# A change to a kernel

A Trainium2 kernel in Tile. Each change is traced through the code before it is run; then its result is given, and at the end why.

## The inputs

From the reference program:

~~~python
D_MODEL = 1024
BATCH = 1
SEQ = 256
DEPTH = 1
CTX_LEN = 256
GRID_W = 64
HEAD_DIM = 64
GQA_HEADS = 8
GQA_KV_HEADS = 2
GQA_GROUP = GQA_HEADS // GQA_KV_HEADS
DIFF_HEADS = 4
DIFF_V_DIM = 2 * HEAD_DIM
MIX_WIDTH = GQA_HEADS * HEAD_DIM + DIFF_HEADS * DIFF_V_DIM
A_Q_COLS = GQA_HEADS * HEAD_DIM
A_KV_COLS = GQA_KV_HEADS * HEAD_DIM
B_QK_COLS = DIFF_HEADS * 2 * HEAD_DIM
B_V_COLS = DIFF_HEADS * DIFF_V_DIM
QKV_COLS = A_Q_COLS + 2 * A_KV_COLS + 2 * B_QK_COLS + B_V_COLS
Q_BLOCK = 128
ROPE_THETA = 10000.0
N_EXPERTS = 32
TOP_K = 4
D_FF = D_MODEL
SWIGLU_ALPHA = 1.702
SWIGLU_LIMIT = 7.0
EXPERT_BLOCK = 128
N_MOD = 6
EPS = 1e-6
DEPTH_2 = 2
N_MIXERS = 2
N_RET = (DEPTH_2 + 1) // 2
N_S5 = DEPTH_2 // 2
RET_HEADS = 4
RET_DK = D_MODEL // RET_HEADS
RET_DV = 2 * RET_DK
RET_QK = RET_HEADS * RET_DK
RET_V = RET_HEADS * RET_DV
RET_PROJ = 2 * RET_QK + 2 * RET_V
RET_CHUNK = 128
ROPE_BASE = 10000.0
S5_GROUP = 16
S5_GROUPS = D_MODEL // S5_GROUP
S5_STATE = 64
def setup_inputs(seed=0):
    out = dict(first_inputs(seed))
    for name, value in second_inputs(seed + 1).items():
        if name != "x":
            out[name + "_2"] = value
    return out
def setup_inputs(seed=0):
    import zlib
    import numpy as np
    out = dict(_drawn_inputs(seed))
    spreads = {}
    factors = {'g_attn': 3.538,
     'gqa_q_norm': 8.0,
     'gqa_k_norm': 8.0,
     'b_router': 3.978,
     'b_in': 8.0,
     'b_out': 8.0,
     's5_lam_re_2': 64.0,
     's5_log_dt_2': 16.211,
     's5_b_re_2': 25.743,
     's5_b_im_2': 24.979,
     's5_c_re_2': 23.706,
     's5_c_im_2': 28.024,
     'ffn_conv_b_2': 5.172,
     'final_norm_g_2': 7.944,
     'diff_subln': 3.825,
     's5_lam_im_2': 5.839}
    for name, (base, spread) in spreads.items():
        noise = np.random.default_rng([zlib.crc32(name.encode()), seed]).standard_normal(out[name].shape)
        drawn = base * np.exp(spread * noise) if base else spread * noise
        out[name] = __import__('jax').numpy.asarray(drawn.astype(out[name].dtype))
    for name, factor in factors.items():
        out[name] = (out[name] * factor).astype(out[name].dtype)
    return out
~~~

## The kernel

This version passes the check below. Parts that the changes do not touch are left out, as marked.

~~~python
from contextlib import ExitStack
import concourse.bass as bass
import concourse.tile as tile
from concourse import mybir
from concourse._compat import with_exitstack
from concourse.masks import make_identity
F32 = mybir.dt.float32
F32R = mybir.dt.float32r
I32 = mybir.dt.int32
U32 = mybir.dt.uint32
ACTF = mybir.ActivationFunctionType
ALU = mybir.AluOpType
AX = mybir.AxisListType
PSUM = bass.MemoryType.PSUM
EPS = 1e-6
# ... lines 16 to 21 stand in the diff
WHOLE_UP = (2, 6, 10, 14)
WHOLE_DOWN = (2, 6)
FIXED = 2
WIDE = 4
SLOTS = 64
S5W = 2816
INV2PI = 0.15915494309189535
MAGIC = 12582912.0
TWOPI = (6.28125, 0.0019352435488253832, 6.363125e-08)
HALFPI = 1.5707963267948966
PI_IN = 3.1415925
PV = {}
def bc(ap, dim, n):
    a = list(ap.ap)
    a.insert(dim, [0, n])
    return bass.AP(tensor=ap.tensor, offset=ap.offset, ap=a)
class Ctx:
    pass
class Stream:
    def __init__(self, nc, pool, n, width):
        self.nc, self.pool, self.n, self.width = nc, pool, n, width
        self.sources, self.tiles, self.more, self.once = [], {}, None, {}
        self.issued = self.at = 0
        self.held = {}
    def add(self, srcs):
        self.sources += srcs
    def extend(self, pool, n, last):
        self.more = (pool, n, self.issued, last)
    def issue(self, done):
        while self.issued < len(self.sources):
            i, pool, n = self.issued, self.pool, self.n
            if i in self.once:
                self.load(self.once.pop(i)())
                continue
            if self.more and self.more[2] <= i < self.more[3] and (i - self.more[2]) % (self.n + self.more[1]) >= self.n:
                pool, n = self.more[:2]
            held = self.held.setdefault(id(pool), [])
            if len(held) >= n and held[-n] >= done:
                break
            held.append(i)
            self.load(pool.tile([128, self.width], F32, tag="w", name="w"))
    def load(self, t):
        src = self.sources[self.issued]
        if callable(src):
            src = src()
        self.nc.sync.dma_start(out=t, in_=src)
        self.tiles[self.issued] = t
        self.issued += 1
    def get(self):
        self.issue(self.at)
        self.at += 1
        return self.tiles.pop(self.at - 1)
class Parts:
# ... lines 75 to 99 left out
def rsqrt(nc, pool, ss, n, scale, tag, e=None):
# ... lines 101 to 108 left out
    for _ in range(3):
# ... lines 110 to 123 left out
class Columns:
# ... lines 125 to 127 left out
    def step(self, bank=None):
        g = self.g
        v = g.nc.vector
        blk, h = divmod(self.n % 4, 2)
        if self.n % 4 == 0:
            self.acc = self.pool.tile([128, 1024], F32, tag="acc2", name="acc2")
        dst = self.acc[:, blk * 512:(blk + 1) * 512]
        for k in range(4):
            if k % 2 == 0:
                w = g.wa.get()
            cc = self.cond[:, h * 4 + k:h * 4 + k + 1]
            wk = w[:, k % 2 * 512:(k % 2 + 1) * 512]
            if h == 0 and k == 0:
                v.tensor_scalar(out=dst, in0=wk, scalar1=cc, scalar2=None, op0=ALU.mult)
            else:
                v.scalar_tensor_tensor(out=dst, in0=wk, scalar=cc, in1=dst, op0=ALU.mult, op1=ALU.add)
        self.n += 1
        if self.n % 4 == 0:
            grp = self.n // 4 - 1
            b = bank()
            for m in range(8):
                g.nc.tensor.matmul(out=b[:, m:m + 1], lhsT=self.acc[:, m * 128:(m + 1) * 128], rhs=g.ones[:, :1], start=True, stop=True)
            o = self.out[:, grp * 8:grp * 8 + 8]
            v.tensor_tensor(out=o, in0=b[:, :8], in1=self.bias[:, grp * 8:grp * 8 + 8], op=ALU.add)
            if grp in self.scales:
                v.tensor_scalar(out=o, in0=o, scalar1=1.0, scalar2=None, op0=ALU.add)
# ... lines 154 to 186 left out
def attention_block(tc, g):
    nc, A, ws = tc.nc, g.A, g.ws
    v, s, pe = nc.vector, nc.scalar, nc.tensor
    xT1 = g.xT1
    with ExitStack() as es:
        g.wa.pool = es.enter_context(tc.tile_pool(name="wada", bufs=NADA, side="right"))
# ... lines 193 to 217 left out
        e = c1.tile([128, 16], F32, name="ce")
        s.activation(out=e, in_=cv, func=ACTF.Exp, scale=-1.0)
        v.tensor_scalar(out=e, in0=e, scalar1=1.0, scalar2=None, op0=ALU.add)
        v.reciprocal(out=e, in_=e)
        v.tensor_tensor(out=cs.rearrange("p j k -> p (j k)"), in0=cv, in1=e, op=ALU.mult)
        pt = bank("pt")
        for b4 in range(4):
            pm = bank("pm")
            for h in range(2):
                w = g.w1.get()
                for k in range(4):
                    pe.matmul(out=pm[:2, :], lhsT=cs[:, :, h * 4 + k], rhs=w[:, k * 512:(k + 1) * 512],
                              start=(h == 0 and k == 0), stop=(h == 1 and k == 3))
            row = pl.tile([2, 512], F32, tag="row", name="row")
            s.copy(out=row, in_=pm[:2, :])
            for j in range(4):
                m = b4 * 4 + j
                pe.transpose(out=pt[:, 2 * m:2 * m + 2], in_=row[:, j * 128:(j + 1) * 128], identity=g.ident[:2, :2])
        mod = c1.tile([128, 16, 2], F32, name="mod")
        v.tensor_tensor(out=mod, in0=pt[:, :32].rearrange("p (m j) -> p m j", j=2),
                        in1=bc(g.pv("b_ada")[:, :16], 2, 2), op=ALU.add)
        v.tensor_scalar(out=mod[:, 8:], in0=mod[:, 8:], scalar1=1.0, scalar2=None, op0=ALU.add)
        v.tensor_tensor(out=mod[:, 8:], in0=mod[:, 8:], in1=bc(g.pv("g_attn"), 2, 2), op=ALU.mult)
        xT = px.tile([128, 8, 512], F32, name="xT")
        ss = c1.tile([128, 4], F32, name="ss")
        toks = [xr[:, 0], xr[:, 1], ct[:, 0], ct[:, 1]]
        for i, t in enumerate(toks):
            s.activation(out=xT[:, 2 * i:2 * i + 2].rearrange("p a b -> p (a b)"), in_=t, func=ACTF.Square, accum_out=ss[:, i:i + 1])
        rs = rsqrt(nc, c1, ss, 4, 1.0 / 1024, "r0")
        dg = px.tile([128, 4, 128], F32, name="dg")
        for i in range(4):
            v.tensor_scalar(out=dg[:, i], in0=g.ident, scalar1=rs[:, i:i + 1], scalar2=None, op0=ALU.mult)
        for k in range(8):
            b = bank()
            for i in range(4):
                pe.matmul(out=b[:, i * 128:(i + 1) * 128], lhsT=toks[i][:, k * 128:(k + 1) * 128], rhs=dg[:, i], start=True, stop=True)
            s.copy(out=xT[:, k], in_=b)
        for k in range(0, 8, 2):
            b = bank()
            for j in range(4):
                pe.transpose(out=b[:, j * 128:(j + 1) * 128], in_=xr[:, j % 2, (k + j // 2) * 128:(k + j // 2 + 1) * 128], identity=g.ident)
            s.copy(out=xT1[:, k:k + 2], in_=b.rearrange("p (k t) -> p k t", k=2))
        hh = g.hw.tile([128, 8, 512], F32R, tag="h", name="hh")
        hl = g.hw.tile([128, 8, 512], F32R, tag="h", name="hl")
        for k in range(8):
            for j in range(2):
                sl = slice(j * 256, (j + 1) * 256)
                s.activation(out=hh[:, k, sl], in_=xT[:, k, sl], func=ACTF.Identity,
                             scale=mod[:, 8 + k, j:j + 1], bias=mod[:, k, j:j + 1])
                v.tensor_scalar(out=xT[:, k, sl], in0=xT[:, k, sl], scalar1=mod[:, 8 + k, j:j + 1],
                                scalar2=mod[:, k, j:j + 1], op0=ALU.mult, op1=ALU.add)
            v.tensor_tensor(out=hl[:, k], in0=xT[:, k], in1=hh[:, k].bitcast(F32), op=ALU.subtract)
        es_x.close()
# ... lines 271 to 279 stand in the diff
        pa = es_a.enter_context(tc.tile_pool(name="pa", bufs=1))
        tp = es_a.enter_context(tc.tile_pool(name="tp", bufs=2))
        vt = pa.tile([128, 4, 640], F32, name="vt")
        kaT = pa.tile([128, 512], F32, name="kaT")
        kbT = pa.tile([128, 4, 512], F32, name="kbT")
        qT = pa.tile([128, 8, 256], F32, name="qT")
        cg = c1.tile([128, 2, 2, 2, 64], F32, name="cg")
        for j in range(2):
            for t in range(2):
                for f in range(2):
                    v.tensor_tensor(out=cg[:, j, t, f], in0=rope[:, t, f], in1=gn[:, 2 * j + f], op=ALU.mult)
        def rotated(src, out, C, S, nh):
            t1 = tp.tile([128, 512], F32, tag="t1", name="t1", bufs=1)
            t2 = tp.tile([128, 512], F32, tag="t2", name="t2", bufs=1)
            n = nh * 64
            x4 = src.rearrange("p (a h i) -> p a h i", h=2, i=16)
            o4 = t2[:, :n].rearrange("p (a h i) -> p a h i", h=2, i=16)
            S4 = bc(S, 1, nh).rearrange("p n (a h i) -> p n a h i", h=2, i=16)
            v.tensor_tensor(out=t1[:, :n].rearrange("p (n d) -> p n d", d=64),
                            in0=src.rearrange("p (n d) -> p n d", d=64), in1=bc(C, 1, nh), op=ALU.mult)
            for hf in range(2):
                v.tensor_tensor(
                    out=o4[:, :, hf].rearrange("p (n a) i -> p n a i", a=2),
                    in0=x4[:, :, 1 - hf].rearrange("p (n a) i -> p n a i", a=2),
                    in1=S4[:, :, :, hf], op=ALU.mult)
            if out is None:
                out = t1[:, :n]
            v.tensor_tensor(out=out, in0=t1[:, :n], in1=t2[:, :n], op=ALU.add)
            return out
        def heads_rsqrt(src, nh, tag):
            q2 = tp.tile([128, 512], F32, tag="t1", name="q2", bufs=1)
            s.activation(out=q2[:, :nh * 64], in_=src, func=ACTF.Square)
            r = sm.tile([128, 8], F32, tag="r" + tag, name="r")
            v.tensor_reduce(out=r[:, :nh], in_=q2[:, :nh * 64].rearrange("p (n d) -> p n d", d=64), axis=AX.X, op=ALU.add)
            return rsqrt(nc, sm, r[:, :nh], nh, 1.0 / 64, "q" + tag)
        def to_T(src, dst):
            n = dst.shape[1]
            b = bank1("t")
            for j in range(n):
                pe.transpose(out=b[:, j * 128:(j + 1) * 128], in_=src[:, j * 128:(j + 1) * 128], identity=g.ident)
            s.copy(out=dst, in_=b[:, :n * 128].rearrange("p (n q) -> p n q", n=n))
        lm = c1.tile([128, 2, 64], F32, name="lm")
        d3 = dl.rearrange("p (a b d) -> p a b d", a=2, b=2)
        v.tensor_tensor(out=lm, in0=d3[:, :, 0], in1=d3[:, :, 1], op=ALU.mult)
        l2 = c1.tile([128, 2], F32, name="l2")
        v.tensor_reduce(out=l2, in_=lm, axis=AX.X, op=ALU.add)
        s.activation(out=l2, in_=l2, func=ACTF.Exp)
        nlam = c1.tile([128, 1], F32, name="nlam")
        v.tensor_tensor(out=nlam, in0=l2[:, 1:2], in1=l2[:, 0:1], op=ALU.subtract)
        v.tensor_scalar(out=nlam, in0=nlam, scalar1=-(0.8 - 0.6 * 1.0), scalar2=None, op0=ALU.add)
        mix = g.sqp.tile([128, 8, 256], F32, tag="sq", name="mix")
        at = es_a.enter_context(tc.tile_pool(name="at", bufs=2))
        pend = {}
# ... lines 333 to 397 left out
        def attend(heads):
            n = len(heads)
            for i in range(n + 2):
# ... lines 401 to 406 left out
                ada_step(2 if i % 2 else 1)
        def project(n, toks):
            bs = {t: bank() for t in toks}
            per = 1024 // n
            for h in range(8 // per):
# ... lines 412 to 420 left out
                if h % 2 == 1:
                    ada_step()
# ... lines 423 to 486 left out
        with tc.high_priority(offset=-2 * LOW):
            angles(tc, g, g.cst, es.enter_context(tc.tile_pool(name="ang", bufs=1, side="right")))
def router(tc, g, mp, rp, ps):
    nc, A = tc.nc, g.A
# ... lines 491 to 611 left out
def experts(tc, g, mp):
# ... lines 613 to 617 left out
    with ExitStack() as es:
# ... lines 619 to 623 left out
        py = es.enter_context(tc.tile_pool(name="pY", bufs=2, space=PSUM))
# ... lines 625 to 695 left out
        def glu(e, what, blk=0):
# ... lines 697 to 708 left out
            elif what == 5:
                if blk == 0:
                    act[e] = [m2.tile([128, 8, 2, 64], F32R, tag="ae", name="ae") for _ in range(2 if e == WIDE else 1)]
# ... lines 712 to 730 left out
        def down(e, k):
            if k == 0:
                yb[e] = [py.tile([128, 512], F32, tag="y", name="yb") for _ in range(2)]
# ... lines 734 to 766 left out
        def plan(i):
            p, q = i - 1, i - 2
            todo = []
            if i == 0:
                todo += [(8, start_sum, -1)] + [(12 + u, start_sum, u) for u in range(4)]
            if i == 3:
                todo += [(12, left_over, tc, g, mp, bk)]
            if 0 <= q < NT:
                todo += [(0, evac_y, q, 0), (1, evac_y, q, 1)]
            if 0 <= p < NT:
                todo += [(0, bias, p, 1), (0, glu, p, 1), (1, glu, p, 2), (2, glu, p, 3), (4, glu, p, 4), (5, glu, p, 5), (7, glu, p, 6),
                         (8, scatter_sel, p, 0), (9, scatter_sel, p, 1), (11, scatter_sel, p, 2)]
                if p == WIDE:
                    todo += [(8, fold, p, 0, 1), (9, bias, p, 0), (9, glu, p, 0), (9, fold, p, 1, 1), (10, glu, p, 1, 1), (10, bias, p, 1),
                             (11, glu, p, 2), (12, glu, p, 3), (13, glu, p, 4), (14, glu, p, 5, 1), (15, glu, p, 6)]
            if i + 1 in group and group[i + 1][0] == i + 1:
                gr = group[i + 1]
                todo += [(2, gather_sel, gr), (3, gather, gr, 0, 0), (5, gather, gr, 0, 1), (6, gather, gr, 1, 0), (7, gather, gr, 0, 2),
                         (8, gather, gr, 1, 1), (10, gather, gr, 1, 2)]
            for gr in [list(range(x, x + 2)) for x in range(0, NT, 2)]:
                if gr[-1] in (q, q - 1):
                    u = 2 * (q - gr[-1])
                    todo += [(12, scatter, gr, u, 0), (13, scatter, gr, u, 1), (14, scatter, gr, u + 1, 0), (15, scatter, gr, u + 1, 1)]
            if i < NT:
                todo += [(16 + n, evac, i, n) for n in range(4)]
                todo += [(20, fold, i, 0), (22, fold, i, 1), (22, bias, i, 0), (23, glu, i, 0)]
            return todo
        for i in range(NT + 3):
            todo = plan(i)
            if i == 1:
                g.es_hw.close()
                m4 = es.enter_context(tc.tile_pool(name="m4", bufs=5))
                ws.stream.extend(es.enter_context(tc.tile_pool(name="mw", bufs=NMORE)), NMORE, 13 + 32 * 12 - 2)
            for st in range(24):
# ... lines 801 to 804 left out
                for x in todo:
# ... lines 806 to 808 left out
    nc, A = tc.nc, g.A
# ... lines 810 to 886 left out
    nc, A = tc.nc, g.A
# ... lines 888 to 977 left out
def s5_parts(tc, g, c, tp, ps):
    nc, A = tc.nc, g.A
# ... lines 980 to 1015 left out
    tt(b1, bi, fr, ALU.mult)
    tt(t[:, 0], br, fi, ALU.mult)
    tt(b1, b1, t[:, 0], ALU.add)
    powers(u, 0, 3, b0, b1, g.apr, False)
    with tc.high_priority():
        for j in range(2):
            for h in range(2):
                r = slice(64 * h, 64 * h + 64)
                s.copy(out=R[r, j, :, :, h].rearrange("p q s f -> p s q f"), in_=u[r, j])
    u = tp.tile([128, 2, 4, 4, 16], F32, tag="s5u", name="s5u")
    powers(u, 0, 4, cr, ci, g.ap[:, 1:], True)
    with tc.high_priority():
        for j in range(2):
            for h in range(2):
                r = slice(64 * h, 64 * h + 64)
                ca = CA[j].rearrange("p q (n h f) -> p n q h f", n=5, h=2)[r, :, :, h]
                s.activation(out=ca[:, 0], in_=bcin[r, 2 + j], func=ACTF.Copy, scale=1.0 - 2.0 * j)
                s.copy(out=ca[:, 1:], in_=u[r, j])
        for j in range(2):
            b = ps()
            for q in range(4):
                pe.transpose(out=b[:, q * 128:(q + 1) * 128], in_=R[:, j, q].rearrange("p s h f -> p (s h f)"), identity=g.ident)
            s.copy(out=RT[:, :, j], in_=b.rearrange("p (q m) -> p q m", q=4))
        nc.sync.dma_start(out=g.s5dram[c][:, :2304], in_=o)
        b = ps()
        for q in range(4):
            for j in range(2):
                pe.matmul(out=b[:32, q * 128:(q + 1) * 128], lhsT=R[:, j, q, 3].rearrange("p h f -> p (h f)"), rhs=CA[j][:, q, :128],
                          start=(j == 0), stop=(j == 1))
        K = tp.tile([32, 4, 4, 32], F32, tag="s5K", name="s5K")
        s.copy(out=K, in_=b[:32].rearrange("p (q n m) -> p q n m", q=4, n=4))
        dd = tp.tile([32, 4, 32], F32, tag="s5d", name="s5d")
        tt(dd, bc(g.ident[:32, :32], 1, 4), bc(g.s5d[:, q0:q0 + 4], 2, 32), ALU.mult)
        tt(K[:, :, 0], K[:, :, 0], dd, ALU.add)
        for st in range(4):
            s.copy(out=T[32 * st:32 * st + 32, :, 32 * st:128], in_=K[:, :, :4 - st].rearrange("p q n m -> p q (n m)"))
        nc.sync.dma_start(out=g.s5dram[c][:, 2304:], in_=T.rearrange("p q n -> p (q n)"))
def second_block(tc, g, out):
    nc, A, ws, ada = tc.nc, g.A, g.ws, g.ada
    v, s, pe = nc.vector, nc.scalar, nc.tensor
    es = ExitStack()
    b2 = es.enter_context(tc.tile_pool(name="b2", bufs=1))
    tm = es.enter_context(tc.tile_pool(name="tm", bufs=2))
    psb = es.enter_context(tc.tile_pool(name="ps3", bufs=4, space=PSUM))
    psc = es.enter_context(tc.tile_pool(name="ps3c", bufs=2, space=PSUM))
    psx = es.enter_context(tc.tile_pool(name="ps3x", bufs=1, space=PSUM))
    pss = es.enter_context(tc.tile_pool(name="ps3s", bufs=1, space=PSUM))
    def bank(name="b"):
        return psb.tile([128, 512], F32, tag="b", name=name)
    def core_bank(name="c"):
        return psc.tile([128, 512], F32, tag="c", name=name)
    def small_bank(name="s"):
# ... lines 1068 to 1076 stand in the diff
            with tc.high_priority(offset=-LOW):
                if i < 2:
                    s5_powers(tc, g, i, s5p)
                else:
                    s5_parts(tc, g, i - 2, s5p, later_bank)
        prepared[0] += n
    xT = g.xT1
    g.wa = g.wa2
    g.wa.pool = es.enter_context(tc.tile_pool(name="wada2", bufs=NADA2))
    hh = b2.tile([128, 8, 256], F32R, name="h2h")
    hl = b2.tile([128, 8, 256], F32R, name="h2l")
    def squares(tag="sq"):
        return g.sqp.tile([128, 8, 256], F32, tag="sq", name="sq")
    def spread_to(r, tag="R"):
        b = small_bank()
        spread(g, tm, r, b[:, :256])
        R = tm.tile([128, 256], F32, tag=tag, name="R", bufs=1)
        s.copy(out=R, in_=b[:, :256])
        return R
    def inverse(sq, tag="n"):
        b = small_bank()
        column_sums(g, b, sq)
        return rsqrt(nc, tm, b[:, :2], 2, 1.0 / 1024, tag, v)
    def modulated(R, sc, sh):
        for k in range(8):
            y = tm.tile([128, 256], F32, tag="mody", name="mody", bufs=2)
            v.scalar_tensor_tensor(out=y, in0=xT[:, k], scalar=sc[:, k:k + 1], in1=R, op0=ALU.mult, op1=ALU.mult)
            s.activation(out=hh[:, k], in_=y, func=ACTF.Identity, bias=sh[:, k:k + 1])
            v.scalar_tensor_tensor(out=hl[:, k], in0=y, scalar=sh[:, k:k + 1], in1=hh[:, k].bitcast(F32), op0=ALU.add, op1=ALU.subtract)
    class Early:
        def __init__(self, sc, sh):
            self.es = ExitStack()
            pool = self.es.enter_context(tc.tile_pool(name="early", bufs=1, side="right"))
            self.sc = sc
            self.h = pool.tile([128, 8, 258], F32R, name="eh")
            self.l = pool.tile([128, 8, 258], F32R, name="el")
            c = (slice(None), slice(None), slice(256, 258))
            s.copy(out=self.h[c], in_=bc(sh, 2, 2))
            v.tensor_tensor(out=self.l[c], in0=bc(sh, 2, 2), in1=self.h[c].bitcast(F32), op=ALU.subtract)
        def put(self, k):
            sck = self.sc[:, k:k + 1]
            s.activation(out=self.h[:, k, :256], in_=xT[:, k], func=ACTF.Copy, scale=sck)
            v.scalar_tensor_tensor(out=self.l[:, k, :256], in0=xT[:, k], scalar=sck, in1=self.h[:, k, :256].bitcast(F32),
                                   op0=ALU.mult, op1=ALU.subtract)
        def products(self):
            self.b = []
            for i in range(4):
                b = bank()
                chunks8(b[:, :258], (self.h, self.l))
                self.b.append(b)
            self.es.close()
        def out(self, i, R, o):
# ... lines 1129 to 1137 left out
    mod = ada.out[:, :48]
# ... lines 1139 to 1167 left out
    with tc.high_priority(offset=-LOW):
# ... lines 1169 to 1172 left out
    def by_token(a):
        bs = [bank() for _ in range(2)]
# ... lines 1175 to 1195 left out
            fp = ef.enter_context(tc.tile_pool(name=f"ffn{l}", bufs=1))
            f2 = ef.enter_context(tc.tile_pool(name=f"ffn{l}t", bufs=2))
            ah = fp.tile([128, 22, 256], F32R, name="ah")
            al = fp.tile([128, 22, 256], F32R, name="al")
            for i in range(22):
                if i < 2:
                    b = f2.tile([128, 512], F32, tag="eo", name="eo")
                    early.out(2 * i + 1, R, b[:, 256:])
                    early.out(2 * i, R, b[:, :256])
                else:
                    b = bank()
                    chunks8(b[:, :256], (hh, hl))
                    chunks8(b[:, 256:], (hh, hl))
                cw = g.pv("conv_w")[:, l * 66:(l + 1) * 66]
                gt = b[:, 256:]
                cv = f2.tile([128, 256], F32, tag="cv", name="cv")
                s.activation(out=cv, in_=gt, func=ACTF.Identity, scale=cw[:, 44 + i:45 + i], bias=g.pv("conv_b")[:, l * 22 + i:l * 22 + i + 1])
                v.scalar_tensor_tensor(out=cv[:, 1:], in0=gt[:, :255], scalar=cw[:, 22 + i:23 + i], in1=cv[:, 1:], op0=ALU.mult, op1=ALU.add)
                v.scalar_tensor_tensor(out=cv[:, 2:], in0=gt[:, :254], scalar=cw[:, i:i + 1], in1=cv[:, 2:], op0=ALU.mult, op1=ALU.add)
                sg = f2.tile([128, 256], F32, tag="sg", name="sg")
                s.activation(out=sg, in_=cv, func=ACTF.Sigmoid)
                v.tensor_tensor(out=cv, in0=b[:, :256], in1=cv, op=ALU.mult)
                v.tensor_tensor(out=cv, in0=cv, in1=sg, op=ALU.mult)
                s.copy(out=ah[:, i], in_=cv)
                v.tensor_tensor(out=al[:, i], in0=cv, in1=ah[:, i].bitcast(F32), op=ALU.subtract)
                between(i)
            return last((ah, al))
    with ExitStack() as er:
        rp = er.enter_context(tc.tile_pool(name="ret", bufs=1))
        es_r = ExitStack()
        r2 = es_r.enter_context(tc.tile_pool(name="ret2", bufs=1))
        dec = r2.tile([128, 4, 256], F32, name="dec")
        nc.scalar.dma_start(out=dec, in_=A["cst_decay"])
        oh = rp.tile([128, 16, 256], F32R, name="oh")
        ol = rp.tile([128, 16, 256], F32R, name="ol")
        def rotated(nm, first=None):
            if first is None:
                b = bank()
                chunks8(b[:, :256], (hh, hl))
                chunks8(b[:, 256:], (hh, hl))
            else:
                b = r2.tile([128, 512], F32, tag="eo" + nm, name="eo")
                for a in range(2):
                    early.out(first + a, R, b[:, a * 256:(a + 1) * 256])
            b3 = b.rearrange("p (a t) -> p a t", a=2)
            t1 = o = r2.tile([128, 2, 256], F32, tag=nm, name=nm)
            t2 = r2.tile([128, 2, 256], F32, tag="t2", name="t2")
            v.tensor_tensor(out=t1, in0=b3, in1=bc(g.rcos, 1, 2), op=ALU.mult)
            v.tensor_tensor(out=t2, in0=b3, in1=bc(g.rsin, 1, 2), op=ALU.mult)
            v.tensor_tensor(out=o[:, 0], in0=t1[:, 0], in1=t2[:, 1], op=ALU.subtract)
            v.tensor_tensor(out=o[:, 1], in0=t2[:, 0], in1=t1[:, 1], op=ALU.add)
            return o
# ... lines 1248 to 1259 stand in the diff
                for c in range(2):
                    pe.matmul(out=b[:, m * 256:m * 256 + 256 - m * 128], lhsT=k[:, c, m * 128:(m + 1) * 128], rhs=q[:, c, m * 128:],
                              start=(c == 0), stop=(c == 1))
            v.tensor_tensor(out=sd[:, 0], in0=b[:, :256], in1=dec[:, h], op=ALU.mult)
            v.tensor_tensor(out=sd[:, 1, 128:], in0=b[:, 256:384], in1=dec[:, h, :128], op=ALU.mult)
            st = r2.tile([128, 2, 6], F32, tag="st", name="st")
            mv = r2.tile([128, 2, 2], F32, tag="mv", name="mv")
            ob = []
            for t in range(2):
                o = core_bank()
                ob.append(o)
                for m in range(t + 1):
                    pe.matmul(out=o, lhsT=sd[:, m, t * 128:(t + 1) * 128], rhs=vs[:, m], start=(m == 0), stop=(m == t))
                v.bn_stats(out=st[:, t], in_=o)
                v.bn_aggr(out=mv[:, t], in_=st[:, t])
            r = rsqrt(nc, r2, mv[:, :, 1], 2, 1.0, "g", v)
            mr = r2.tile([128, 2], F32, tag="mr", name="mr")
            v.scalar_tensor_tensor(out=mr, in0=mv[:, :, 0], scalar=-1.0, in1=r, op0=ALU.mult, op1=ALU.mult)
            gs = r2.tile([128, 2, 512], F32, tag="gs", name="gs")
            bs = by_token((hh, hl))
            for t in range(2):
                s.activation(out=gs[:, t], in_=bs[t], func=ACTF.Sigmoid)
                v.tensor_tensor(out=gs[:, t], in0=bs[t], in1=gs[:, t], op=ALU.mult)
            for t in range(2):
                y = r2.tile([128, 512], F32, tag="y", name="y", bufs=2)
                s.activation(out=y, in_=ob[t], func=ACTF.Identity, scale=r[:, t:t + 1], bias=mr[:, t:t + 1])
                v.tensor_tensor(out=y, in0=y, in1=gs[:, t], op=ALU.mult)
                b = core_bank()
                for j in range(4):
                    pe.transpose(out=b[:, j * 128:(j + 1) * 128], in_=y[:, j * 128:(j + 1) * 128], identity=g.ident)
                b3 = b.rearrange("p (j n) -> p j n", j=4)
# ... lines 1291 to 1309 stand in the diff
    def last0(a):
        es_p.close()
        early, sq = next_norm(sc, sh)
        residual(g, bank, xT, 22, a, gate, sq, early.put)
        return early, sq
    early, sq = ffn(0, mod, early, R, between0, last0)
    R = normed(early, sq, sc, sh)
    with ExitStack() as e5:
        p5 = e5.enter_context(tc.tile_pool(name="s5m", bufs=1))
        q5 = e5.enter_context(tc.tile_pool(name="s5t", bufs=2))
        uT = p5.tile([128, 8, 256], F32, name="uT")
        U = p5.tile([128, 32, 64], F32, name="U")
        M = p5.tile([128, 2, 4, 64], F32, name="M")
        v.memset(M, 0.0)
        U4 = U.rearrange("p (c q) j -> p q c j", q=4)
        u4 = uT.rearrange("p c (j s) -> p s c j", s=4)
        y4 = g.sqp.tile([128, 8, 256], F32, tag="sq", name="y4").rearrange("p a (q j) -> p (a q) j", j=64)
        yv = y4.rearrange("p (c q) j -> p q c j", q=4)
        yb = {}
        def inputs(half):
            if half == 0:
                for d in range(4):
                    early.out(d, R, uT[:, d])
                return
            for d in range(4, 8, 2):
                b = bank()
                chunks8(b[:, :256], (hh, hl))
                chunks8(b[:, 256:], (hh, hl))
                s.copy(out=uT[:, d:d + 2], in_=b.rearrange("p (a t) -> p a t", a=2))
        def shuffle(half):
            cs = slice(4 * half, 4 * half + 4)
            for qq in range(4):
                for st in range(4):
                    (s.copy if (qq + st) % 2 else v.tensor_copy)(out=U4[32 * st:32 * st + 32, qq, cs], in_=u4[32 * qq:32 * qq + 32, st, cs])
        def outputs(half):
            cs = slice(4 * half, 4 * half + 4)
            for qq in range(4):
                for st in range(4):
                    (s.copy if (qq + st) % 2 else v.tensor_copy)(out=u4[32 * qq:32 * qq + 32, st, cs], in_=yv[32 * st:32 * st + 32, qq, cs])
            for h in range(2):
                sl = slice(4 * half + 2 * h, 4 * half + 2 * h + 2)
                s.copy(out=hh[:, sl], in_=uT[:, sl])
                v.tensor_tensor(out=hl[:, sl], in0=uT[:, sl], in1=hh[:, sl].bitcast(F32), op=ALU.subtract)
        def core5(c):
            o = q5.tile([128, 1024], F32, tag="s5i", name="s5i")
            nc.sync.dma_start(out=o, in_=g.s5dram[c][:, :1024])
            o2 = q5.tile([128, S5W - 1024], F32, tag="s5j", name="s5j")
            nc.sync.dma_start(out=o2, in_=g.s5dram[c][:, 1024:])
            E = q5.tile([128, 2, 4, 64], F32, tag="s5e", name="s5e")
            nc.sync.dma_start(out=E, in_=g.s5E[c // 4][:, :, c % 4 * 4:c % 4 * 4 + 4])
            RT = o.rearrange("p (q i m) -> p q i m", q=4, i=2)
            CA = [o2[:, 640 * i:640 * i + 640].rearrange("p (q n) -> p q n", q=4) for i in range(2)]
            T = o2[:, 1280:].rearrange("p (q n) -> p q n", q=4)
            Ec, Es = (E[:, i].rearrange("p q j -> p (q j)") for i in range(2))
            m = M[:, c % 2]
            s.copy(out=m[:, :, 1:], in_=bc(g.m4[:, 4 * c:4 * c + 4], 2, 63))
            m = m.rearrange("p q j -> p (q j)")
            b = bank()
            for q in range(4):
                for i in range(2):
                    pe.matmul(out=b[:, i * 256 + q * 64:i * 256 + q * 64 + 64], lhsT=RT[:, q, i], rhs=U[:, 4 * c + q], start=True, stop=True)
            b3 = b.rearrange("p (i x) -> p i x", i=2)
            t1 = q5.tile([128, 2, 256], F32, tag="t1", name="t1")
            t2 = q5.tile([128, 2, 256], F32, tag="t2", name="t2")
            v.tensor_tensor(out=t1, in0=b3, in1=bc(Ec, 1, 2), op=ALU.mult)
            v.tensor_tensor(out=t2, in0=b3, in1=bc(Es, 1, 2), op=ALU.mult)
            z = q5.tile([128, 2, 256], F32, tag="z", name="z", bufs=1)
            v.tensor_tensor(out=t1[:, 0], in0=t1[:, 0], in1=t2[:, 1], op=ALU.add)
            v.tensor_tensor(out=t1[:, 1], in0=t1[:, 1], in1=t2[:, 0], op=ALU.subtract)
            for i in range(2):
                v.tensor_tensor_scan(out=z[:, i], data0=m, data1=t1[:, i], initial=0.0, op0=ALU.mult, op1=ALU.add)
            v.tensor_tensor(out=t1, in0=z, in1=bc(Ec, 1, 2), op=ALU.mult)
            v.tensor_tensor(out=t2, in0=z, in1=bc(Es, 1, 2), op=ALU.mult)
            S = q5.tile([128, 2, 4, 64], F32, tag="S", name="S")
            nc.gpsimd.memset(S[:, :, :, 0:1], 0.0)
            t1q, t2q = (t.rearrange("p i (q j) -> p i q j", q=4)[:, :, :, :63] for t in (t1, t2))
            v.tensor_tensor(out=S[:, 0, :, 1:], in0=t1q[:, 0], in1=t2q[:, 1], op=ALU.subtract)
            v.tensor_tensor(out=S[:, 1, :, 1:], in0=t2q[:, 0], in1=t1q[:, 1], op=ALU.add)
            if c % 2 == 0:
                yb[0] = core_bank()
            for q in range(4):
                yo = yb[0][:, (c % 2 * 4 + q) * 64:(c % 2 * 4 + q) * 64 + 64]
                pe.matmul(out=yo, lhsT=T[:, q], rhs=U[:, 4 * c + q], start=True, stop=False)
                for i in range(2):
                    pe.matmul(out=yo, lhsT=CA[i][:, q, 32:], rhs=S[:, i, q], start=False, stop=(i == 1))
            if c % 2 == 1:
                yf = y4[:, 8 * (c // 2):8 * (c // 2) + 8].rearrange("p q j -> p (q j)")
                t = q5.tile([128, 512], F32, tag="t2", name="g1")
                s.activation(out=t, in_=yb[0], func=ACTF.Square)
                v.tensor_scalar(out=t, in0=t, scalar1=0.044715, scalar2=1.0, op0=ALU.mult, op1=ALU.add)
                v.tensor_tensor(out=t, in0=yb[0], in1=t, op=ALU.mult)
                s.activation(out=t, in_=t, func=ACTF.Sigmoid, scale=2.0 * 0.7978845608028654)
                v.tensor_tensor(out=yf, in0=yb[0], in1=t, op=ALU.mult)
# ... lines 1403 to 1411 stand in the diff
        core5_steps(0, 2)
        shuffle(1)
        core5_steps(2, 4)
        outputs(0)
        core5_steps(4, 8)
        outputs(1)
        sc, sh = mod[:, 32:40], mod[:, 24:32]
        early, sq = next_norm(sc, sh)
        for d in range(8):
            b = bank()
            chunks8(b[:, :256], (hh, hl))
            chunks8(b[:, 256:], (hh, hl))
            sg = q5.tile([128, 2, 256], F32, tag="t1", name="sg")[:, 0]
            s.activation(out=sg, in_=b[:, 256:], func=ACTF.Sigmoid)
            v.tensor_tensor(out=sg, in0=b[:, :256], in1=sg, op=ALU.mult)
            v.scalar_tensor_tensor(out=xT[:, d], in0=sg, scalar=mod[:, 16 + d:17 + d], in1=xT[:, d], op0=ALU.mult, op1=ALU.add)
            s.activation(out=sq[:, d], in_=xT[:, d], func=ACTF.Square)
            early.put(d)
    R = normed(early, sq, sc, sh)
    gfp = es.enter_context(tc.tile_pool(name="gfp", bufs=1))
    gf = gfp.tile([128, 1024], F32, name="gf")
    nc.scalar.dma_start(out=gf, in_=A["final_g"].partition_broadcast(128))
    def last1(a):
        sq = squares()
        residual(g, bank, xT, 22, a, mod[:, 40:48], sq)
        return sq
    sq = ffn(1, mod, early, R, lambda i: ada_step() if i < 4 else None, last1)
    r = inverse(sq)
    for t in range(2):
        o = gfp.tile([128, 1024], F32, tag="fo", name="fo", bufs=2)
        for h in range(2):
            b = bank()
            for k in range(4):
                pe.transpose(out=b[:, k * 128:(k + 1) * 128], in_=xT[:, 4 * h + k, t * 128:(t + 1) * 128], identity=g.ident)
            v.scalar_tensor_tensor(out=o[:, h * 512:(h + 1) * 512], in0=b, scalar=r[:, t:t + 1], in1=gf[:, h * 512:(h + 1) * 512], op0=ALU.mult, op1=ALU.mult)
        nc.sync.dma_start(out=out[t * 128:(t + 1) * 128, :], in_=o)
    es.close()
@with_exitstack
def tile_body(ctx, tc, A, out, dbg=None, stop=3):
    nc = tc.nc
    g = Ctx()
    g.A, g.dbg, g.nc = A, dbg, nc
    pass
    cst = ctx.enter_context(tc.tile_pool(name="cst", bufs=1))
    wst = ctx.enter_context(tc.tile_pool(name="wstage", bufs=NSTAGE))
    wsp = ctx.enter_context(tc.tile_pool(name="wsplit", bufs=AHEAD + 2))
    st = Stream(nc, wst, NSTAGE, 2048)
    g.ws, g.w1, g.wa = Parts(nc, st, wsp), Stream(nc, wst, NSTAGE, 2048), Stream(nc, None, NADA, 1024)
    g.wa2 = Stream(nc, None, NADA2, 1024)
    index = {}
    def turn(a, i, k):
        if i < FIXED:
            return a[i, k]
        def src():
            if i not in index:
                index[i] = nc.sync.value_load(g.turn[0:1, i:i + 1], min_val=0, max_val=31)
            return a[bass.ds(index[i], 1)].rearrange("e k p c -> p (e k) c")[:, k]
        return src
# ... lines 1470 to 1477 stand in the diff
    for i in range(33):
        at = 2 * len(st.sources)
        if i < 32:
            g.ws.whole |= {at + x for x in WHOLE_UP if i != WIDE}
            st.add([turn(A["w_in"], i, k) for k in range(8)])
        if i >= 1:
            at = 2 * len(st.sources)
            g.ws.whole |= {at + x for x in WHOLE_DOWN if i - 1 != WIDE}
            st.add([turn(A["w_out"], i - 1, k) for k in range(4)])
    rw = A["ret_w_in"]
    for h in range(4):
        st.add([rw[j] for j in (h, 4 + h, 8 + 2 * h, 9 + 2 * h, 16 + 2 * h, 17 + 2 * h)])
    st.add([A["ret_w_out"][i] for i in range(8)])
    for l in range(2):
        st.add([A["ffn_up"][l, i] for i in range(22)])
        st.add([A["ffn_down"][l, i] for i in range(11)])
        if l == 0:
            st.add([A["s5_w_in"][i] for i in range(4)])
            st.add([A["s5_glu"][i] for i in range(8)])
    def dump(nm, t):
        nc.sync.dma_start(out=dbg[nm], in_=t)
    g.dump = dump
    pvt = cst.tile([128, A["pvec"].shape[1]], F32, name="pvt")
    nc.scalar.dma_start(out=pvt, in_=A["pvec"])
    g.pv = lambda a, b=None: pvt[:, PV[a][0]:PV[b or a][1]]
    g.ident = cst.tile([128, 128], F32, name="ident")
    make_identity(nc, g.ident)
    g.ones = cst.tile([128, 128], F32, name="ones")
    nc.vector.memset(g.ones, 1.0)
    g.subln = cst.tile([128, 1], F32, name="subln")
    nc.vector.tensor_scalar(out=g.subln, in0=g.pv("diff_subln"), scalar1=1.0 - (0.8 - 0.6 * 1.0), scalar2=None, op0=ALU.mult)
    es_hw = g.es_hw = ExitStack()
    g.hw = es_hw.enter_context(tc.tile_pool(name="hw", bufs=2, side="right"))
    g.sqp = ctx.enter_context(tc.tile_pool(name="sqp", bufs=1))
    g.xT1 = cst.tile([128, 8, 256], F32, name="xT1")
    g.mod1 = cst.tile([128, 32], F32, name="mod1")
    mod2 = cst.tile([128, 96], F32, name="mod2")
    g.wr = cst.tile([128, 8, 32], F32, name="wr")
    nc.scalar.dma_start(out=g.wr, in_=A["w_router"])
    g.br = cst.tile([128, 32], F32, name="br")
    nc.gpsimd.dma_start(out=g.br, in_=A["b_router"].partition_broadcast(128))
    g.iota = cst.tile([128, 128], F32, name="iota")
    nc.gpsimd.iota(g.iota, pattern=[[1, 128]], base=0, channel_multiplier=0, allow_small_or_imprecise_dtypes=True)
    if stop >= 3:
        g.c2 = cst.tile([128, 8], F32, name="c2")
        e = cst.tile([128, 8], F32, name="c2e")
        nc.scalar.activation(out=e, in_=g.pv("c_2"), func=ACTF.Exp, scale=-1.0)
        nc.vector.tensor_scalar(out=e, in0=e, scalar1=1.0, scalar2=None, op0=ALU.add)
        nc.vector.reciprocal(out=e, in_=e)
        nc.vector.tensor_tensor(out=g.c2, in0=g.pv("c_2"), in1=e, op=ALU.mult)
        g.s5d = cst.tile([32, 32], F32, name="s5d")
        nc.scalar.dma_start(out=g.s5d, in_=A["s5_d"])
        g.cst = cst
        g.ada = Columns(g, g.c2, mod2, g.pv("ada_b"), (1, 4, 7, 10))
# ... lines 1532 to 1561 left out
def host_arrays(inputs):
# ... lines 1563 to 1571 left out
    I = {k: np.asarray(a) for k, a in inputs.items()}
    d = {}
    d["x"], d["ctx"] = I["x"][0], I["ctx"][0]
    wa = I["w_ada"][0]
    d["w_ada1"] = cat(colblocks(wa[:, :2048], 512, 4))
    d["w_ada2"] = cat(colblocks(wa[:, 2048:], 512, 4))
# ... lines 1578 to 1603 left out
    d["ada_w"] = np.concatenate([colblocks(I["ada_w_2"][l], 512, 4) for l in range(2)], axis=0)
# ... lines 1605 to 1639 left out
    d["pvec"] = np.concatenate([a for _, a in parts], axis=1)
    return {k: np.ascontiguousarray(a) for k, a in d.items()}
def kernel(**inputs):
# ... lines 1643 to 1647 left out
    A = {k[3:-5]: nc.dram_tensor(k, a.shape, mybir.dt.from_np(a.dtype), kind="ExternalInput").ap() for k, a in arrays.items()}
# ... lines 1649 to 1653 left out
~~~

## The check

Each version is built for the chip and then run in the instruction-level simulator with its race detector on. The run must end, and the outputs must be finite and agree with the reference within bounds. A version can fail by a data race, a semaphore race, a deadlock, NaN or inf, wrong values, a read of memory that it has not written, or a refusal by the build. The simulator fills memory that was never written with NaN and refuses most reads of bytes that still belong to an earlier tile. Tile gives a tile its slot at its first write; tiles of one tag take their slots in the order in which the code first writes them, while other ready work may be reordered; a deadlock over slots is found when the kernel is built.

## Change 1, to the kernel above

~~~diff
--- before.py
+++ after.py
@@ -16,6 +16,11 @@
 NSTAGE = 4
 NADA = 2
 NADA2 = 2
+NL0 = 8
+ADA_RET = 16
+ADA_F0 = 8
+ADA_S5 = 12
+PREP_RET = 4
 NMORE = 3
 AHEAD = 2
 LOW = 200
@@ -271,9 +276,11 @@
         g.ada1 = ada = Columns(g, cs[:, 0], g.mod1, g.pv("b_ada")[:, 16:], (2,))
         ada.pool = g.cst
         g.ada.pool = g.cst
-        todo = [ada] * 16 + [g.ada] * 8
+        todo = [ada] * 16 + [g.ada] * NL0
+        slots = [0, len(todo)]
         def ada_step(n=1):
-            for _ in range(min(n, len(todo))):
+            slots[0] += n
+            for _ in range(min(len(todo) - slots[1] + slots[1] * slots[0] // 33, len(todo))):
                 with tc.high_priority(offset=-LOW):
                     todo.pop(0).step(lambda: bank1("s"))
         es_a = es.enter_context(ExitStack())
@@ -1068,9 +1075,12 @@
         return pss.tile([128, 512], F32, tag="s", name=name)
     def later_bank(name="x"):
         return psx.tile([128, 512], F32, tag="x", name=name)
-    def ada_step():
-        with tc.high_priority(offset=-LOW):
-            ada.step(later_bank)
+    def ada_step(n=1):
+        for _ in range(min(n, 48 - ada.n)):
+            with tc.high_priority(offset=-LOW):
+                ada.step(later_bank)
+    def share(n, i, of):
+        return n * (i + 1) // of - n * i // of
     prepared = [0]
     def prepare(n=1):
         for i in range(prepared[0], min(prepared[0] + n, 10)):
@@ -1248,12 +1258,12 @@
         for h in range(4):
             q = rotated("q", 0 if h == 0 else None)
             k = rotated("k", 2 if h == 0 else None)
-            ada_step()
+            ada_step(share(ADA_RET, 4 * h, 16))
             vs = r2.tile([128, 2, 512], F32, tag="vs", name="vs")
             bs = by_token((hh, hl))
             for t in range(2):
                 s.copy(out=vs[:, t], in_=bs[t])
-            ada_step()
+            ada_step(share(ADA_RET, 4 * h + 1, 16))
             sd = r2.tile([128, 2, 256], F32, tag="sd", name="sd")
             b = core_bank()
             for m in range(2):
@@ -1291,19 +1301,18 @@
                 d = (slice(None), slice(4 * h, 4 * h + 4), slice(t * 128, (t + 1) * 128))
                 s.copy(out=oh[d], in_=b3)
                 v.tensor_tensor(out=ol[d], in0=b3, in1=oh[d].bitcast(F32), op=ALU.subtract)
-            ada_step()
-            ada_step()
-            prepare()
+            ada_step(share(ADA_RET, 4 * h + 2, 16))
+            ada_step(share(ADA_RET, 4 * h + 3, 16))
+            prepare(share(PREP_RET, h, 4))
         es_r.close()
         sc, sh = mod[:, 32:40], mod[:, 24:32]
         early, sq = next_norm(sc, sh)
         residual(g, bank, xT, 16, (oh, ol), mod[:, 16:24], sq, early.put)
     R = normed(early, sq, sc, sh)
     def between0(i):
-        if i % 2 == 0 and i < 16:
-            ada_step()
-        if i % 3 == 2:
-            prepare()
+        ada_step(share(ADA_F0, i, 22))
+        if i < 20:
+            prepare(share(10 - PREP_RET, i, 20))
     gate = mod[:, 40:48]
     mod = ada.out[:, 48:]
     sc, sh = mod[:, 8:16], mod[:, 0:8]
@@ -1403,9 +1412,7 @@
         def core5_steps(a, b):
             for c in range(a, b):
                 core5(c)
-                ada_step()
-                if c % 2:
-                    ada_step()
+                ada_step(share(ADA_S5, c, 8))
         inputs(0)
         shuffle(0)
         inputs(1)
@@ -1470,8 +1477,8 @@
     def halves(a):
         return [a[i][:, h * 1024:(h + 1) * 1024] for i in range(a.shape[0]) for h in range(2)]
     g.w1.add([A["w_ada1"][i] for i in range(8)])
-    g.wa.add(halves(A["w_ada2"]) + halves(A["ada_w"])[:16])
-    g.wa2.add(halves(A["ada_w"])[16:])
+    g.wa.add(halves(A["w_ada2"]) + halves(A["ada_w"])[:2 * NL0])
+    g.wa2.add(halves(A["ada_w"])[2 * NL0:])
     st.add([A["w_qkv"][i] for i in range(9)])
     g.ws.whole |= set(range(2 * len(st.sources), 2 * len(st.sources) + 8))
     st.add([A["w_o"][i] for i in range(4)])
~~~

### Trace

1. The diff in order.
 - Hunk 1 adds the constants NL0 = 8, ADA_RET = 16, ADA_F0 = 8, ADA_S5 = 12, PREP_RET = 4.
 - Hunk 2 changes the attention `ada_step`: a counter `slots` spreads 24 column steps over 33 slots. It touches the `wada` tiles, tag `acc2`, `bank1("s")`, `g.mod1` and `mod2`.
 - Hunk 3 gives the second block's `ada_step` a count capped by `48 - ada.n`, and adds `share`.
 - Hunks 4 and 5 pass shares of ADA_RET and PREP_RET in the retention loop, and rewrite `between0` for `ada_step` and `prepare`.
 - Hunk 6 uses `share(ADA_S5, c, 8)` in `core5_steps`.
 - Hunk 7 splits the `ada_w` halves at `2 * NL0`.

2. Stream split. A `step` calls `g.wa.get()` for k = 0 and 2, so it takes two half tiles. `w_ada2` is 4096 columns: 8 column blocks by 2 row groups, 16 tiles, 32 halves, which is 16 steps of `ada`. `ada_w` is 2 layers of 12 by 2 tiles, 96 halves, 48 steps. `[:2 * NL0]` is `[:16]`, the old number, enough for 8 steps; `g.wa2` keeps 80 halves, enough for 40. The data of this hunk are unchanged.

3. Attention arithmetic. `slots` starts as [0, 24]. The loop count is `len(todo) - 24 + 24 * slots[0] // 33`, meaning target minus done. Slot 1: 24//33 = 0, no step. Slot 2: 48//33 = 1, one step. Slot 17: 408//33 = 12. Slot 32: 768//33 = 23. Slot 33: 24. The target never falls, so the count is never negative, and `min(..., len(todo))` bars a pop from an empty list even past slot 33.

4. Are there 33 slots? If fewer, `mod2` columns 8:16 would stay unwritten when the second block reads them. `project(n, toks)` has per = 1024//n and calls `ada_step()` at odd h: n = 512 gives h = 0..3 and two calls, n = 256 gives one. That is one call per weight tile; `w_qkv` has 9 tiles (QKV_COLS = 512+256+1024+512 = 2304 = 9 × 256), so 9 slots. `attend(heads)` runs n+2 trips with 1, 2, 1, 2...: n = 8 gives 5+10 = 15, n = 4 gives 3+6 = 9. With 8 GQA heads and 4 differential heads that is 24. The sum is 9+15+9 = 33, exactly the divisor. The call lines of `attend` and `project` are left out, but the printed bodies and head counts reproduce the constant.

5. Is `g.mod1` complete before its readers? `ada` comes first in `todo` and is done at target 16: 24*22//33 = 16, slot 22. If the four-head attend comes last, 24 slots precede it and the target there is already 17. Even with the eight-head one last, slot 22 falls inside it. The gate belongs after the attention output, which needs all of `mix`. The readers are in left-out lines; nothing printed puts one earlier.

6. The accumulator `acc2`. Both objects take it from `g.cst`, bufs=1. `ada` ends at n = 16 and `g.ada` at n = 8, both multiples of 4, so no accumulator is left half built when the other object allocates. The final matmuls of each group read `acc` before the next group's first write in code order, and the pool's release tracks them.

7. PSUM in attention. Group ends now fall at slots 6, 11, 17, 22, 28, 33 rather than about 4, 8, ..., 24. Could a bank be requested while all slots of its tag wait on later code? A `step` takes the bank, writes 8 columns and reads them in the same call, so it holds nothing across calls. The old group ends also fell both in `project` and in `attend`, at the same call sites. The bank counts behind `bank1` are in left-out lines; the printed part shows no held tile that would close a cycle.

8. Stream slots. `get` issues with done = `at`; tile i loads only if `held[-2] < at`. At at = 5, tile 6 needs tile 4, whose vector reads are already emitted. Only spacing changes, so the sync queue does not gain a DMA waiting on a reader emitted after it. By the 24th step 48 halves have been taken, and the pool `wada` closes with none pending.

9. Retention loop. `share(16, i, 16)` is (i+1) - i = 1 for i = 4h..4h+3, so 16 steps, one at each old place. `ada.n` goes 8 → 24, groups 2 to 5, covering columns 16:48. The gate 16:24, shift and scale 24:40 and gate 40:48 are written before `next_norm` and `residual` in code order. `share(4, h, 4)` is 1, so `prepared` reaches 4.

10. `between0`. `share(8, i, 22)`: i = 0 gives 8//22 = 0; i = 2 gives 24//22 - 16//22 = 1; i = 21 gives 8-7 = 1. The sum is 8, `ada.n` 32, groups 6 and 7, columns 48:64. `last0` runs after the loop and reads `mod[:, 0:16]` of the second half, exactly those. The final group closes at i = 21, still emitted before `last0`.

11. Could a prepare be missed before `es_p.close()`? `share(6, i, 20)`: i = 0 gives 0, i = 3 gives 24//20 - 18//20 = 1, i = 19 gives 6-5 = 1; total 6, so `prepared` = 10. Items 0 and 1 are the powers, 2 to 9 the eight parts, so every `g.s5dram[c]` is written before `core5(c)` loads it. `prepare(0)` has an empty range and adds 0. The bank of `later_bank`, tag `x` bufs=1, is used wholly within each sequential call by either user.

12. S5 and the last FFN. `share(12, c, 8)` gives 1, 2, 1, 2, ..., the old pattern; `ada.n` 32 → 44, groups 8 to 10, columns 64:88, read only after `core5_steps(4, 8)`. The lambda's `ada_step()` for i < 4 brings 48; gate 88:96 is read in `last1`. The cap `48 - ada.n` never bites. `share` is defined ahead of its calls, and no new operand or memory type appears.

13. Weighing. Outside attention the totals and the order against readers equal the old ones, with only the spacing in `between0` moved. The riskiest access is the second block's first read of `mod2` columns 0:16, which needs the slots to reach 33; `24 * slots[0] // 33` with 9+15+9 slots closes it, subject to left-out call sites. The forecast is that the version meets the check.

Verdict before the run: it passes the check (chance of passing: 88 in 100).

### Result

The version passed the check.

## Why change 1 passed

A near version read memory that it had not written, or went out of bounds:

~~~text
RuntimeError: Attempt to read data for sbuf tensor mod2_83 (id: 12) accessed memory that's uninitialized
~~~

From that version to this one:

~~~diff
--- before.py
+++ after.py
@@ -281,5 +281,5 @@
         def ada_step(n=1):
             slots[0] += n
-            for _ in range(min(len(todo) - slots[1] + slots[1] * slots[0] // 34, len(todo))):
+            for _ in range(min(len(todo) - slots[1] + slots[1] * slots[0] // 33, len(todo))):
                 with tc.high_priority(offset=-LOW):
                     todo.pop(0).step(lambda: bank1("s"))
~~~

Change 1 could most easily break at the end of attention. The 24 column steps are now doled out by a running target, and the loop must reach 24 before the second block starts reading `mod2`. The printed shapes give 33 slots: nine in `project` (nine `w_qkv` tiles of 2048 columns, one `ada_step()` each) and 15 + 9 in `attend` for eight and four heads. The target `slots[1] * slots[0] // 33` is then 24 * 33 // 33 = 24, so `g.ada` gets its eighth step. That step closes group 1 and writes columns 8:16.

In the near version the divisor is 34: 24 * 33 // 34 = 792 // 34 = 23. One step stays in `todo`, `g.ada` stops at n = 7, and `if self.n % 4 == 0` never writes group 1 in attention. The message names `mod2_83` as uninitialized, which matches. The reader is not named; it is likely the first use of the scale columns 8:16 in the second block, before the retention steps. The deciding rule is in the code (target against slot count); the message confirms it.

The trace in hindsight. The forecast was right. Step 4 decided it: it rebuilt 9 + 15 + 9 = 33 slots and named unwritten columns 8:16 of `mod2` as the danger, which the near version's message bears out. Recounted: slot 17 gives 12, slot 22 gives 16, slot 32 gives 23; `between0` adds 8 steps and 6 prepares; S5 adds 12. Step 4 rested on left-out call sites of `project` and `attend`. Step 5 rested on left-out readers of `g.mod1`, and step 7 on left-out bank counts. The result settles those doubts for this build and the simulator only; a chip run is not run.

To carry over. When a change spreads a fixed number of producer steps over call slots by integer division, count the slots actually called from the shapes and check that the final quotient equals the full number before the first reader of the last group.
